# A change to a kernel

A Trainium2 kernel in raw Bass for eight cores. Each change is traced through the code before it is run; then its result is given, and at the end why.

## The inputs

From the reference program:

~~~python
D_MODEL = 1024
BATCH = 8
SEQ = 2048
DEPTH = 1
GLA_HEADS = 4
GLA_DK = 64
GLA_DV = 128
GLA_GATE_RANK = 16
GLA_GATE_NORMALIZER = 16.0
GLA_CHUNK = 64
MLA_HEADS = 8
MLA_NOPE = 64
MLA_ROPE = 32
MLA_QK = MLA_NOPE + MLA_ROPE
MLA_V = 64
MLA_Q_RANK = 256
MLA_KV_RANK = 128
ROPE_BASE = 10000.0
Q_BLOCK = 128
GLA_WIDTH = GLA_HEADS * GLA_DV
MLA_WIDTH = MLA_HEADS * MLA_V
MIX_WIDTH = GLA_WIDTH + MLA_WIDTH
IN_SPLITS = (GLA_HEADS * GLA_DK, GLA_HEADS * GLA_DK, GLA_WIDTH, GLA_WIDTH,
             GLA_GATE_RANK, GLA_GATE_RANK, MLA_Q_RANK, MLA_KV_RANK, MLA_ROPE)
IN_WIDTH = sum(IN_SPLITS)
N_GROUPS = 4
EXPERTS_PER_GROUP = 8
TOP_K_IN_GROUP = 2
D_EXPERT = 256
EPS = 1e-6
kernel_name = 'hybrid_gla_mla_hmoe_encoder_block'
def setup_inputs(seed: int = 0) -> dict:
    key = jax.random.key(seed)
    ks = jax.random.split(key, 24)
    L = DEPTH
    f32 = jnp.float32
    def nrm(k, shape, fan_in):
        return jax.random.normal(k, shape, f32) * fan_in ** -0.5
    def gain(k, shape):
        return 1.0 + 0.05 * jax.random.normal(k, shape, f32)
    def bias(k, shape):
        return 0.01 * jax.random.normal(k, shape, f32)
    return {
        'x': jax.random.normal(ks[0], (BATCH, SEQ, D_MODEL), f32),
        'positions': jnp.broadcast_to(jnp.arange(SEQ, dtype=jnp.int32)[None, :], (BATCH, SEQ)),
        'norm1_gain': gain(ks[1], (L, D_MODEL)),
        'w_in': nrm(ks[2], (L, D_MODEL, IN_WIDTH), D_MODEL),
        'gla_gk_fwd_w': nrm(ks[3], (L, GLA_GATE_RANK, GLA_HEADS * GLA_DK), GLA_GATE_RANK),
        'gla_gk_fwd_b': bias(ks[4], (L, GLA_HEADS * GLA_DK)),
        'gla_gk_bwd_w': nrm(ks[5], (L, GLA_GATE_RANK, GLA_HEADS * GLA_DK), GLA_GATE_RANK),
        'gla_gk_bwd_b': bias(ks[6], (L, GLA_HEADS * GLA_DK)),
        'gla_out_gain': gain(ks[7], (L, GLA_DV)),
        'mla_q_gain': gain(ks[8], (L, MLA_Q_RANK)),
        'mla_w_qb': nrm(ks[9], (L, MLA_Q_RANK, MLA_HEADS * MLA_QK), MLA_Q_RANK),
        'mla_kv_gain': gain(ks[10], (L, MLA_KV_RANK)),
        'mla_w_kvb': nrm(ks[11], (L, MLA_KV_RANK, MLA_HEADS * (MLA_NOPE + MLA_V)), MLA_KV_RANK),
        'q_norm_gain': gain(ks[12], (L, MLA_QK)),
        'k_norm_gain': gain(ks[13], (L, MLA_QK)),
        'w_out': nrm(ks[14], (L, MIX_WIDTH, D_MODEL), MIX_WIDTH),
        'norm2_gain': gain(ks[15], (L, D_MODEL)),
        'w_router_group': nrm(ks[16], (L, D_MODEL, N_GROUPS), D_MODEL),
        'b_router_group': bias(ks[17], (L, N_GROUPS)),
        'w_router_expert': nrm(ks[18], (L, D_MODEL, N_GROUPS * EXPERTS_PER_GROUP), D_MODEL),
        'b_router_expert': bias(ks[19], (L, N_GROUPS * EXPERTS_PER_GROUP)),
        'w_expert_gate': nrm(ks[20], (L, N_GROUPS, EXPERTS_PER_GROUP, D_MODEL, D_EXPERT), D_MODEL),
        'w_expert_up': nrm(ks[21], (L, N_GROUPS, EXPERTS_PER_GROUP, D_MODEL, D_EXPERT), D_MODEL),
        'w_expert_down': nrm(ks[22], (L, N_GROUPS, EXPERTS_PER_GROUP, D_EXPERT, D_MODEL), D_EXPERT),
    }
~~~

## The kernel

This version passes the check below. Parts that the changes do not touch are left out, as marked.

~~~python
import contextlib
import math
import numpy as np
import ml_dtypes
import concourse.bass as bass
import concourse.mybir as mybir
from concourse.bass_utils import run_bass_kernel_spmd
F32 = mybir.dt.float32
BF16 = mybir.dt.bfloat16
I32 = mybir.dt.int32
ALU = mybir.AluOpType
AF = mybir.ActivationFunctionType
AX = mybir.AxisListType
S_LEN = 2048
D = 1024
NT = 16
EPS = 1e-6
PI = math.pi
HT = 96
CAP = 2 * HT
HROW = D
HW = HROW // 2
# ... lines 23 to 28 left out
class Op:
    __slots__ = ("eng", "fn", "deps", "signal", "sig", "dma", "dsem", "dval", "alld", "n", "seg", "idx", "nbytes", "tag", "raw")
class Sched:
    ENGS = ("pe", "act", "dve", "pool", "sp")
    def __init__(self, nc, n_dma_sems=None):
        self.nc = nc
        self.ops = {e: [] for e in self.ENGS}
        self.n_dma_sems = dict(n_dma_sems or {"pool": 64, "sp": 24, "act": 8, "dve": 8, "pe": 8})
# ... lines 37 to 41 left out
        self.seg = 0
        self.nops = 0
        self.noresched = set()
# ... lines 45 to 58 left out
    def alias(self, new_names, old_names):
        if self.stopped:
            return
        for nn in new_names:
            tn = self.t(nn)
            for on in old_names:
                to = self.t(on)
                if to.w is not None:
                    tn.r.append(to.w)
                tn.r.extend(to.r)
# ... lines 69 to 82 left out
    def op(self, eng, fn, reads=(), writes=(), dma=False, n=64, nbytes=0, raw=False, after=()):
# ... lines 84 to 88 left out
        o.nbytes = nbytes
        o.seg = self.seg
# ... lines 91 to 94 left out
        o.dma = dma
# ... lines 96 to 98 left out
        reads = self._tl(reads)
        writes = self._tl(writes)
# ... lines 101 to 120 left out
        reads = list(dict.fromkeys(reads))
# ... lines 122 to 143 left out
        if dma:
            self.dma_count[eng] += 1
            self.dma_since_barrier.append(o)
# ... lines 147 to 160 left out
    def reschedule(self):
# ... lines 162 to 171 left out
        for sg in sorted(segs):
# ... lines 173 to 203 left out
            while left:
                best = None
                for e in self.ENGS:
# ... lines 207 to 212 left out
                    for o in rl:
                        st = max(rtime[id(o)], ef)
# ... lines 215 to 221 left out
                st, o = best
                e = o.eng
                ready[e].remove(o)
                d = self._dur(o)
# ... lines 226 to 232 stand in the diff
                for u in users.get(id(o), ()):
# ... lines 234 to 238 left out
        self.ops = new
    def emit(self, es, final_wait_ops=()):
# ... lines 241 to 243 left out
        sems = {e: es.enter_context(nc.semaphore("s_" + e)) for e in self.ENGS}
        dsems = {e: [es.enter_context(nc.semaphore("d_%s_%d" % (e, i)))
# ... lines 246 to 261 left out
        for e in self.ENGS:
            ops = self.ops[e]
# ... lines 264 to 322 left out
def bcast_ap(ap, pattern):
    return bass.AP(ap.tensor, ap.offset, [list(ap.ap[0])] + [list(p) for p in pattern])
def build(debug=False, stop_after=None):
    nc = bass.Bass("TRN2", target_bir_lowering=False)
    dr = lambda n, s, dt=F32: nc.dram_tensor(n, list(s), dt, kind="ExternalInput")
    x_d = dr("x", [S_LEN, D])
    pos_d = dr("pos", [128, NT], I32)
    g1_d = dr("norm1_gain", [1, D])
    win_d = dr("w_in", [D, 1984])
    gkf_w = dr("gla_gk_fwd_w", [16, 256])
    gkf_b = dr("gla_gk_fwd_b", [1, 256])
    gkb_w = dr("gla_gk_bwd_w", [16, 256])
    gkb_b = dr("gla_gk_bwd_b", [1, 256])
    go_d = dr("gla_out_gain", [128, 1])
    gqa_d = dr("mla_q_gain", [1, 256])
    wqb_d = dr("mla_w_qb", [256, 768])
    gkva_d = dr("mla_kv_gain", [1, 128])
    wkvb_d = dr("mla_w_kvb", [128, 1024])
    gqn_d = dr("q_norm_gain", [1, 96])
    gkn_d = dr("k_norm_gain", [1, 96])
# ... lines 343 to 351 left out
    invf_d = dr("c_invf", [128, 32])
    tri_d = dr("c_tri", [128, 128], BF16)
    rtc_d = dr("c_route", [128, 128])
    lrb_d = dr("c_lrbias", [64, 1])
# ... lines 356 to 366 left out
    S = Sched(nc)
    A = Alloc(nc)
    op = S.op
    final_ops = []
    with contextlib.ExitStack() as es:
        PW = [es.enter_context(nc.psum_tensor("pb%d" % i, [128, 1024], F32)) for i in range(4)]
        PWb = [p.bitcast(BF16) for p in PW]
        P = [PW[i // 2][:, (i % 2) * 512:(i % 2) * 512 + 512] for i in range(8)]
        Pb = [PWb[i // 2][:, (i % 2) * 1024:(i % 2) * 1024 + 1024] for i in range(8)]
        PN = ["P%d" % i for i in range(8)]
# ... lines 377 to 381 left out
        def dma(q, out, in_, reads=(), writes=(), **kw):
            return op(q, lambda e: e.dma_start(out=out, in_=in_, **kw), reads=reads, writes=writes, dma=True,
                      nbytes=fsz(out) * 4 * 128)
        def act(out, in_, func, reads, writes, **kw):
            return op("act", lambda e: e.activation(out=out, in_=in_, func=func, **kw), reads=reads, writes=writes,
                      n=fsz(out))
# ... lines 388 to 390 left out
        def tt(eng, out, in0, in1, o, reads, writes):
            return op(eng, lambda e: e.tensor_tensor(out=out, in0=in0, in1=in1, op=o), reads=reads, writes=writes,
                      n=fsz(out))
        def ts(eng, out, in0, s1, s2, o0, o1, reads, writes):
            if o1 is None:
                return op(eng, lambda e: e.tensor_scalar(out=out, in0=in0, scalar1=s1, scalar2=None, op0=o0),
                          reads=reads, writes=writes, n=fsz(out))
            return op(eng, lambda e: e.tensor_scalar(out=out, in0=in0, scalar1=s1, scalar2=s2, op0=o0, op1=o1),
                      reads=reads, writes=writes, n=fsz(out))
        def stt(out, in0, sc, in1, o0, o1, reads, writes):
            return op("dve", lambda e: e.scalar_tensor_tensor(out=out, in0=in0, scalar=sc, in1=in1, op0=o0, op1=o1),
                      reads=reads, writes=writes, n=fsz(out))
        def mm(out, lhsT, rhs, start, stop, reads, writes):
            return op("pe", lambda e: e.matmul(out, lhsT=lhsT, rhs=rhs, start=start, stop=stop),
                      reads=reads, writes=writes, n=fsz(rhs) * (4 if rhs.dtype == F32 else 1))
        def tr(out, in_, ident, reads, writes):
            return op("pe", lambda e: e.transpose(out=out, in_=in_, identity=ident), reads=reads, writes=writes, n=128)
        def cp(eng, out, in_, reads, writes):
            if eng == "act":
                return act(out, in_, AF.Copy, reads, writes)
            return op(eng, lambda e: e.tensor_copy(out=out, in_=in_), reads=reads, writes=writes, n=fsz(out))
        def memset(eng, ap, val, writes):
            return op(eng, lambda e: e.memset(ap, val), writes=writes, n=fsz(ap))
        def bcast_row(dram, n):
            return bass.AP(dram, 0, [[0, 128], [1, n]])
# ... lines 416 to 436 left out
        mixM = A("mixM", [128, 4, S_LEN], BF16, at=M0)
        qhT = A("qhT", [128, 8, S_LEN], BF16, at=QH0)
        khT = A("khT", [128, 8, S_LEN], BF16, at=KH0)
        vA = A("vA", [128, 4, NT, 192], BF16, at=VA0)
        rp = region(WKP, SB_END)
        gout = rp("gout", [128, 1], F32)
# ... lines 443 to 446 left out
        hT = R("hT", [128, 8, 1024], BF16)
# ... lines 448 to 450 left out
        wg = R("w_in_gla", [128, 8, 1568], BF16)
        wlr = R("wlr", [128, 8, 64], BF16)
        cs = R("cs", [128, NT, 64], F32)
        gqa = R("gqa", [128, 384], F32)
        gqk = R("gqkr", [128, 2, 32], F32)
        gcol = R("gcol", [128, 2], F32)
        st1 = R("st1", [128, 8], F32)
        invf = R("invf", [128, 32], F32)
        posi = R("posi", [128, NT], I32)
        posf = R("posf", [128, NT], F32)
        lrb = R("lrb", [64, 1], F32)
# ... lines 462 to 465 left out
        ab = [R("ab%d" % i, [128, 384], BF16) for i in range(2)]
        abT = [R("abT%d" % i, [128, 3, 128], BF16) for i in range(2)]
        sqn = R("sqn", [128, 16, 96], BF16)
        rg = [R("rg%d" % i, [128, 16, 32], F32) for i in range(2)]
        rg2 = R("rg2", [128, 16, 48], F32)
        rb = R("rb", [128, 16, 32], F32)
        qkf = [R("qkf%d" % i, [128, 16, 96], BF16) for i in range(2)]
        MR = region(M0, QH0)
# ... lines 474 to 476 left out
        lrst = MR("lrst", [64, 512], F32)
        pad0 = MR("pad0", [HT, HW], F32)
        waug = MR("waug", [64, 512], F32)
# ... lines 480 to 490 left out
        def stage_piece(after=()):
            if npc[0] >= 32 * NPC:
                return
            e_ = ORDER[npc[0] // NPC]
            c_ = npc[0] % NPC
            npc[0] += 1
            op("pool", lambda e: e.dma_start(out=wbf[e_ * 128:(e_ + 1) * 128, c_ * PCW:(c_ + 1) * PCW],
                                             in_=bass.AP(wexp_d, e_ * 128 * 6144 + c_ * PCW, [[6144, 128], [1, PCW]])),
               writes=["wbf%d_%d" % (e_, c_)], dma=True, nbytes=PCW * 4 * 128, after=after)
            S.dma_since_barrier.pop()
        S.noresched.add(S.seg)
        dma("sp", xt[0][:, :], x_d[0:128, :], writes=["xt0"])
# ... lines 503 to 531 stand in the diff
        dma("pool", wrbf[:, 4:36], wre_d[:, :], writes=["wrbf"])
        dma("pool", wobf[:, :], wout_d[:, :], writes=["wobf"])
        S.dma_since_barrier = S.dma_since_barrier[:-3]
# ... lines 535 to 566 left out
        def st_A1(t):
# ... lines 568 to 570 left out
            sI = "A%d" % i
# ... lines 572 to 582 left out
        def st_E1a(t):
            i = t % 2
            sI = "_%d" % i
# ... lines 586 to 588 left out
            act(sqjb[:, 256:384], P[0][:, 256:384], AF.Square, ["P0"], ["stqA" + sI],
                accum_out=stq[i][:, 1:2], scale=SQ2)
# ... lines 591 to 599 stand in the diff
            p1v = Pb[0][:, 0:384].rearrange("p (c n) -> p c n", c=3)
# ... lines 601 to 605 left out
        def st_E2(t):
            i = t % 2
            sI = "_%d" % i
# ... lines 609 to 634 left out
        def st_Lr(t):
            i = t % 2
# ... lines 637 to 645 stand in the diff
            tt("pool", rb[:, :, :], rg2[:, :, 16:48], c2, ALU.mult, ["rg2", "cs"], ["rb"])
            tt("pool", qkf[i][:, :, 64:96], rg[i][:, :, :], rb[:, :, :], ALU.add, ["rg" + sI, "rb"], ["qkf" + sI])
        def st_Lt(t, half):
            i = t % 2
            sI = "_%d" % i
            tsl = slice(t * 128, (t + 1) * 128)
            p6v = Pb[1][:, :].rearrange("p (h n) -> p h n", h=8)
# ... lines 653 to 662 stand in the diff
            hn = "hT_%d" % (g % 2)
            bk = 6 + nst["b"] % 2
            nst["b"] += 1
            if kind == "v":
                t = 4 * g + idx
                for kc in range(8):
                    mm(P[bk][:, :], hT[:, kc, hslot(t)], wg[:, kc, 512:1024], kc == 0, kc == 7, [hn, "wg"], [PN[bk]])
# ... lines 670 to 675 stand in the diff
                    lhsT = wg[:, kc, idx * 128:(idx + 1) * 128]
                elif kind == "k":
                    lhsT = wg[:, kc, 256 + idx * 128:256 + (idx + 1) * 128]
                elif kind == "g":
                    lhsT = wg[:, kc, 1024 + idx * 128:1024 + (idx + 1) * 128]
# ... lines 681 to 687 stand in the diff
                if kind == "q":
                    ts("dve", qkst[u][:, :], P[bk][:, :], 0.125, None, ALU.mult, None, [PN[bk]], ["qkst%d" % u])
                else:
# ... lines 691 to 708 stand in the diff
            def has(k):
# ... lines 710 to 732 left out
            while bq:
# ... lines 734 to 742 stand in the diff
            if i == 0:
                op("sp", lambda e: e.dma_start(out=bass.AP(hbuf, 32 * S_LEN * HW, [[HW, HT], [1, HW]]), in_=pad0[:, :]),
                   reads=["pad0"], writes=["hpre0"], dma=True, nbytes=HT * HW * 4, after=after)
                S.dma_since_barrier.pop()
            s_, g_ = divmod(i, 4)
            op("sp", lambda e: e.dma_start(out=bass.AP(hbuf, g_ * 8 * S_LEN * HW + s_ * HT * HW, [[HW, HT], [S_LEN * HW, 8], [1, HW]]),
                                           in_=bcast_ap(pad0[:, :], [[0, 8], [1, HW]])),
               reads=["pad0"], writes=["hpre%d" % (i + 1)], dma=True, nbytes=HT * 8 * HW * 4, after=after)
            S.dma_since_barrier.pop()
        PVf = A("PV", [128, NT, D], F32, at=W0)
        PVb = PVf.bitcast(BF16)
        kd = A("kd", [128, NT, 512], BF16, at=KD0)
# ... lines 755 to 757 left out
        dec = R("dec", [128, 4, 32], F32)
# ... lines 759 to 766 left out
        smask = R("smask", [128, QW], BF16)
# ... lines 768 to 773 stand in the diff
        memset("pool", smask[:, :], 1.0, ["smask"])
# ... lines 775 to 791 left out
        def d1_iter(itd):
            hp, r_ = divmod(itd, 8)
            qd, d_ = divmod(r_, 2)
            dh = d_ * 2 + hp
# ... lines 796 to 799 left out
            qv = PVf[:, 4 * qd:4 * qd + 4, 768:896]
# ... lines 801 to 807 stand in the diff
            Es, esn = EbL[cnt["e"] % 2], "Eb%d" % (cnt["e"] % 2)
# ... lines 809 to 850 left out
        Sst = [A("Sst%d" % i, [128, 32, 128], BF16, at=(KH0, KH0 + 8 * K1, QH0, QH0 + 8 * K1)[i]) for i in range(4)]
        Sf = [[A("Sf%d_%d" % (i, v), [128, 128], F32, at=D1A + i * 1024 + v * 512) for v in range(2)] for i in range(4)]
# ... lines 853 to 865 stand in the diff
                n = step if d_ == 0 else 31 - step
# ... lines 867 to 884 stand in the diff
        for h in range(8):
            even = (h % 2 == 0)
            vrows = slice(0, 64) if even else slice(64, 128)
# ... lines 888 to 896 stand in the diff
                        sgsp[idx * 512:(idx + 1) * 512, :].rearrange("(g p) n -> p g n", p=128),
                        reads=["sgsp%d" % idx], writes=["sgT"])
            for qg in range(4):
# ... lines 900 to 917 left out
                op("dve", lambda e, vrows=vrows, srows=srows, ob=ob: e.reciprocal(out=rcb[vrows, :], in_=P[ob][srows, :]),
                   reads=[PN[ob]], writes=["rcb"], n=2500)
# ... lines 920 to 927 stand in the diff
                    d2_step(2 * (it - 16))
# ... lines 929 to 932 left out
        S.barrier()
        ER = region(KH0 + 16 * K1, VA0)
        xt2 = [ER("xt2_%d" % i, [128, D], F32) for i in range(2)]
# ... lines 936 to 938 left out
        NHB = 8
        X = PVf
        hbF = A("hb2", [128, NHB, HW], F32, at=HB0)
        hb2 = hbF.bitcast(BF16)
        WR_ = region(WK0, WK0 + 8 * K1)
        smb = [WR_("smb%d" % i, [128, 2, 2, 128], BF16) for i in range(2)]
# ... lines 945 to 947 left out
        VR = region(VA0 + 16 * K1, VA0 + 24 * K1)
        sqj2 = VR("sqj2", [128, D], BF16)
        onesf = VR("onesf", [128, 128], F32)
        masks = VR("masks", [128, 256], BF16)
# ... lines 952 to 991 left out
        NRING = len(ring_at)
        wsl = [A("wsl%d" % i, [128, 6144], BF16, at=ring_at[i]) for i in range(NRING)]
        def load_w(i):
            e_ = ORDER[i]
            s_ = i % NRING
# ... lines 997 to 1017 left out
        nload = [0]
# ... lines 1019 to 1039 stand in the diff
                ov = P[obk][:, 0:256].rearrange("p (a n) -> p a n", a=2)
                for hp in range(2):
                    h = hp * 2 + par
                    vt = PVb[:, t, 1536 + h * 128:1664 + h * 128]
                    mm(ov[:, hp, :], vt, smb[par][:, hp, 0, :], True, False, ["vtok", "smb%d" % par], [PN[obk]])
                    mm(ov[:, hp, :], vt, smb[par][:, hp, 1, :], False, False, ["vtok", "smb%d" % par], [PN[obk]])
                    for d_ in range(2):
                        dh = d_ * 2 + hp
                        for c in range(2):
                            n = t * 2 + c
                            cb = pcol(d_, hp, "qb") + c * 64
# ... lines 1051 to 1090 stand in the diff
        def route(q):
# ... lines 1092 to 1097 left out
            wc8 = bcast_ap(rtc[:, 4:12], [[0, 4], [1, 8]])
# ... lines 1099 to 1113 stand in the diff
                mn = n_("m1") if eq is eq1 else n_("m2")
                red(mx[u][:, :], src[u][:, :, :], ALU.max, [sn], [mn])
                tt("dve", c8[u][:, :, :], src[u][:, :, :], bl(mx[u][:, :], 8), ALU.is_equal, [sn, mn], [n_("c8")])
# ... lines 1117 to 1149 stand in the diff
                b = (4 * q + j) % NHB
# ... lines 1151 to 1165 stand in the diff
        cp("dve", cntF[:, :], P[7][:, 0:32], ["P7"], ["cntF"])
# ... lines 1167 to 1187 left out
        NHS, NXT, NY = 4, 3, 2
# ... lines 1189 to 1297 left out
        def tail_pool(e, wait_op):
            n0 = has_over(e, wait_op)
            with e.If(n0 > 0):
# ... lines 1301 to 1306 left out
                with e.Fori(0, n):
                    grab(e, f_["idx"])
                    e.indirect_dma_start(out=fhF[:, :], out_offset=None, in_=hbuf[:, :],
                                         in_offset=bass.IndirectOffsetOnAxis(ap=fI[0:HT, 0:1], axis=0)).then_inc(f_["ld3"], 16)
                    for c in range(3):
                        e.indirect_dma_start(out=fw[:, c * 2048:(c + 1) * 2048], out_offset=None, in_=wexp_d[:, :],
                                             in_offset=bass.IndirectOffsetOnAxis(ap=fI[:, 1 + c:2 + c], axis=0)).then_inc(f_["ld%d" % c], 16)
# ... lines 1314 to 1454 left out
        S.emit(es, final_wait_ops=final_ops)
# ... lines 1456 to 1463 left out
    masks = np.concatenate([mf, mb], axis=1).astype(ml_dtypes.bfloat16)
# ... lines 1465 to 1467 left out
    invf = np.broadcast_to(np.concatenate([invf_hi, invf_lo])[None, :], (128, 32)).copy()
# ... lines 1469 to 1476 left out
    lrb = np.zeros((64, 1), np.float32)
    lrb[16, 0] = 1.0
# ... lines 1479 to 1521 left out
~~~

## The check

Each version is built for the chip and then run in the instruction-level simulator with its race detector on. The run must end, and the outputs must be finite and agree with the reference within bounds. A version can fail by a data race, a semaphore race, a deadlock, NaN or inf, wrong values, a read of memory that it has not written, or a refusal by the build. The simulator fills memory that was never written with NaN and refuses most reads of bytes that still belong to an earlier tile. The race detector takes semaphore waits and drains, with what follows from them, as order. Queue order serves between TensorE's matmuls and transposes, except in the row-tile case below; on another engine it does not order a compute instruction's write after an earlier compute instruction's read, whatever the distance. It also counts as data races, when nothing orders them, two engines on one PSUM bank and 32-partition quadrant, reads included; two matmuls from different row tiles of one tiling mode into one bank and quadrant; and two Pool instructions in which different Q7 cores both read or both write the same 16 partitions, the cores being counted from each operand's start partition. A wait on an engine's compute instruction covers its earlier compute instructions. Most reads of SBUF or PSUM bytes last written under another tensor's name are refused, padding included.

## Change 1, to the kernel above

~~~diff
--- before.py
+++ after.py
@@ -226,7 +226,7 @@
                 efree[e] = st + d
                 fin = st + d
                 if o.dma:
-                    fin = st + 2000.0 + o.nbytes / 150.0
+                    fin = st + 6000.0 + o.nbytes / 100.0
                 done[id(o)] = fin
                 new[e].append(o)
                 left -= 1
@@ -503,29 +503,30 @@
         dma("sp", ident[:, :], ident_d[:, :], writes=["ident"])
         dma("sp", g1[:, :], bcast_row(g1_d, D), writes=["g1"])
         dma("sp", xt[1][:, :], x_d[128:256, :], writes=["xt1"])
-        dma("act", posi[:, :], pos_d[:, :], writes=["posi"])
-        dma("act", invf[:, :], invf_d[:, :], writes=["invf"])
+        dma("sp", posi[:, :], pos_d[:, :], writes=["posi"])
+        dma("sp", invf[:, :], invf_d[:, :], writes=["invf"])
         memset("pool", gcol[:, :], 1.0, ["gcol"])
+        memset("pool", waug[:, :], 0.0, ["waug"])
+        memset("pool", wlr[:, :, :], 0.0, ["wlr"])
         dma("pool", wm[:, :, :], win_d.ap()[:, 1568:1984].rearrange("(c p) n -> p c n", p=128), writes=["wm"])
         dma("pool", wqb[:, :, :], wqb_d.ap().rearrange("(c p) n -> p c n", p=128), writes=["wqb"])
         dma("pool", wkvb[:, :], wkvb_d[:, :], writes=["wkvb"])
         dma("pool", wg[:, :, :], win_d.ap()[:, 0:1568].rearrange("(c p) n -> p c n", p=128), writes=["wg"])
-        memset("pool", wlr[:, :, :], 0.0, ["wlr"])
-        dma("pool", wlr[:, :, 0:16], win_d.ap()[:, 1536:1552].rearrange("(c p) n -> p c n", p=128), reads=["wlr"], writes=["wlr"])
-        dma("pool", wlr[:, :, 32:48], win_d.ap()[:, 1552:1568].rearrange("(c p) n -> p c n", p=128), reads=["wlr"], writes=["wlr"])
-        dma("act", gqa[:, 0:256], bcast_row(gqa_d, 256), writes=["gqa"])
-        dma("act", gqa[:, 256:384], bcast_row(gkva_d, 128), writes=["gqa"])
-        dma("act", gqk[:, 0, :], bass.AP(gqn_d, 64, [[0, 128], [1, 32]]), writes=["gqk"])
-        dma("act", gqk[:, 1, :], bass.AP(gkn_d, 64, [[0, 128], [1, 32]]), writes=["gqk"])
-        dma("act", gcol[0:64, 0:1], bass.AP(gqn_d, 0, [[1, 64], [1, 1]]), reads=["gcol"], writes=["gcol"])
-        dma("act", gcol[0:64, 1:2], bass.AP(gkn_d, 0, [[1, 64], [1, 1]]), reads=["gcol"], writes=["gcol"])
-        dma("act", lrb[:, :], lrb_d[:, :], writes=["lrb"])
-        dma("act", gout[:, :], go_d[:, :], writes=["gout"])
-        memset("pool", waug[:, :], 0.0, ["waug"])
-        dma("act", waug[0:16, 0:256], gkf_w[:, :], reads=["waug"], writes=["waug"])
-        dma("act", waug[16:17, 0:256], gkf_b[:, :], reads=["waug"], writes=["waug"])
-        dma("act", waug[16:17, 256:512], gkb_b[:, :], reads=["waug"], writes=["waug"])
-        dma("act", waug[32:48, 256:512], gkb_w[:, :], reads=["waug"], writes=["waug"])
+        dma("pool", wlr[:, :, 0:16], win_d.ap()[:, 1536:1552].rearrange("(c p) n -> p c n", p=128), reads=["wlr"], writes=["wlra"])
+        dma("pool", wlr[:, :, 32:48], win_d.ap()[:, 1552:1568].rearrange("(c p) n -> p c n", p=128), reads=["wlr"], writes=["wlrb"])
+        dma("sp", gqa[:, 0:256], bcast_row(gqa_d, 256), writes=["gqaq"])
+        dma("sp", gqa[:, 256:384], bcast_row(gkva_d, 128), writes=["gqak"])
+        dma("sp", gqk[:, 0, :], bass.AP(gqn_d, 64, [[0, 128], [1, 32]]), writes=["gqkq"])
+        dma("sp", gqk[:, 1, :], bass.AP(gkn_d, 64, [[0, 128], [1, 32]]), writes=["gqkk"])
+        dma("sp", gcol[0:64, 0:1], bass.AP(gqn_d, 0, [[1, 64], [1, 1]]), reads=["gcol"], writes=["gcolq"])
+        dma("sp", gcol[0:64, 1:2], bass.AP(gkn_d, 0, [[1, 64], [1, 1]]), reads=["gcol"], writes=["gcolk"])
+        def late_consts():
+            dma("sp", lrb[:, :], lrb_d[:, :], writes=["lrb"])
+            dma("sp", gout[:, :], go_d[:, :], writes=["gout"])
+            dma("sp", waug[0:16, 0:256], gkf_w[:, :], reads=["waug"], writes=["waug0"])
+            dma("sp", waug[16:17, 0:256], gkf_b[:, :], reads=["waug"], writes=["waug1"])
+            dma("sp", waug[16:17, 256:512], gkb_b[:, :], reads=["waug"], writes=["waug2"])
+            dma("sp", waug[32:48, 256:512], gkb_w[:, :], reads=["waug"], writes=["waug3"])
         memset("pool", vA[:, :, :, 64:128], 1.0, ["vA1"])
         memset("pool", pad0[:, :], 0.0, ["pad0"])
         dma("pool", wrbf[:, 0:4], wrg_d[:, :], writes=["wrbf"])
@@ -591,9 +592,9 @@
             rsqrt_act(stq[i][:, 2:4], stq[i][:, 0:2], 256, ["stqA" + sI], ["stqB" + sI])
             cp("act", krr[i][:, :], P[0][:, 384:416], ["P0"], ["krr" + sI])
             stt(ab[i][:, 0:256], P[0][:, 0:256], stq[i][:, 2:3], gqa[:, 0:256], ALU.mult, ALU.mult,
-                ["P0", "stqB" + sI, "gqa"], ["ab" + sI])
+                ["P0", "stqB" + sI, "gqaq", "gqak"], ["ab" + sI])
             stt(ab[i][:, 256:384], P[0][:, 256:384], stq[i][:, 3:4], gqa[:, 256:384], ALU.mult, ALU.mult,
-                ["P0", "stqB" + sI, "gqa"], ["ab" + sI])
+                ["P0", "stqB" + sI, "gqaq", "gqak"], ["ab" + sI])
         def st_E1b(t):
             i = t % 2
             sI = "_%d" % i
@@ -637,9 +638,9 @@
             sI = "_%d" % i
             k2 = lambda a: a.rearrange("p (k h) d -> p k h d", k=2)
             tt("pool", k2(rg2[:, :, 0:32]), k2(rg[i][:, :, :]), bcast_ap(gqk[:, 0, :], [[32, 2], [0, 8], [1, 32]]), ALU.mult,
-               ["rg" + sI, "gqk"], ["rg2"])
+               ["rg" + sI, "gqkq", "gqkk"], ["rg2"])
             tt("pool", k2(rg2[:, :, 32:48]), k2(rg[i][:, :, 0:16]), bcast_ap(gqk[:, 0, :], [[32, 2], [0, 8], [1, 16]]), ALU.mult,
-               ["rg" + sI, "gqk"], ["rg2"])
+               ["rg" + sI, "gqkq", "gqkk"], ["rg2"])
             c1 = bcast_ap(cs[:, t, 0:32], [[0, 16], [1, 32]])
             c2 = bcast_ap(cs[:, t, 32:64], [[0, 16], [1, 32]])
             tt("pool", rg[i][:, :, :], rg2[:, :, 0:32], c1, ALU.mult, ["rg2", "cs"], ["rg" + sI])
@@ -653,10 +654,10 @@
             for h in range(8):
                 tr(p6v[0:96, h, :], qkf[i][:, 8 * half + h, :], ident[:, :], ["qkf" + sI, "ident"], ["P1"])
             if half == 0:
-                ts("dve", qhT[0:96, :, tsl], p6v[0:96, :, :], gcol[0:96, 0:1], None, ALU.mult, None, ["P1", "gcol"],
+                ts("dve", qhT[0:96, :, tsl], p6v[0:96, :, :], gcol[0:96, 0:1], None, ALU.mult, None, ["P1", "gcolq", "gcol"],
                    ["qhT_%d" % (t // 4)])
             else:
-                act(khT[0:96, :, tsl], p6v[0:96, :, :], AF.Identity, ["P1", "gcol"], ["khT"], scale=gcol[0:96, 1:2])
+                act(khT[0:96, :, tsl], p6v[0:96, :, :], AF.Identity, ["P1", "gcolk", "gcol"], ["khT"], scale=gcol[0:96, 1:2])
         nst = {"qk": 0, "sg": 0, "b": 0}
         def b2_block(g, kind, idx):
             gs = slice((g % 2) * 512, (g % 2) * 512 + 512)
@@ -670,6 +671,7 @@
                 st_ = vst[t % 2]
                 cp("dve", st_[:, :], P[bk][:, :], [PN[bk]], ["vst%d" % (t % 2)])
                 dma("sp", vsp[t * 128:(t + 1) * 128, :], st_[:, :], reads=["vst%d" % (t % 2)], writes=["vsp%d" % t])
+                S.dma_since_barrier.pop()
                 return
             for kc in range(8):
                 if kind == "q":
@@ -681,7 +683,7 @@
                 else:
                     lhsT = wlr[:, kc, :]
                 mrows = 64 if kind == "lr" else 128
-                mm(P[bk][0:mrows, :], lhsT, hT[:, kc, gs], kc == 0, kc == 7, [hn, "wg", "wlr"], [PN[bk]])
+                mm(P[bk][0:mrows, :], lhsT, hT[:, kc, gs], kc == 0, kc == 7, [hn, "wg", "wlra", "wlrb"], [PN[bk]])
             if kind in ("q", "k"):
                 u = nst["qk"] % 3
                 nst["qk"] += 1
@@ -691,18 +693,22 @@
                     cp("dve", qkst[u][:, :], P[bk][:, :], [PN[bk]], ["qkst%d" % u])
                 r0 = ((idx * 4 + g) * 2 + (0 if kind == "q" else 1)) * 128
                 dma("sp", qksp[r0:r0 + 128, :], qkst[u][:, :], reads=["qkst%d" % u], writes=["qksp%s%d%d" % (kind, idx, g)])
+                S.dma_since_barrier.pop()
             elif kind == "g":
                 u = nst["sg"] % 2
                 nst["sg"] += 1
                 act(sgst[u][:, :], P[bk][:, :], AF.Silu, [PN[bk]], ["sgst%d" % u])
                 r0 = (idx * 4 + g) * 128
                 dma("sp", sgsp[r0:r0 + 128, :], sgst[u][:, :], reads=["sgst%d" % u], writes=["sgsp%d" % idx])
+                S.dma_since_barrier.pop()
             else:
                 act(lrst[:, :], P[bk][0:64, :], AF.Identity, [PN[bk], "lrb"], ["lrst"], bias=lrb[:, :])
                 dma("sp", lrsp[g * 64:(g + 1) * 64, :], lrst[:, :], reads=["lrst"], writes=["lrsp%d" % g])
+                S.dma_since_barrier.pop()
         B2Q = [[("k", 0), ("k", 1), ("q", 0)], [("q", 1), ("v", 0), ("v", 1)], [("v", 2), ("v", 3), ("lr", 0)],
                [("g", 0), ("g", 1), ("g", 2), ("g", 3)]]
         st_A1(0)
+        late_consts()
         st_A1(1)
         rope_tables()
         for step in range(NT + 5):
@@ -734,9 +740,9 @@
                 b2_block(*bq.pop(0))
             if has(1):
                 st_E1b(step - 1)
-            if step >= 2:
-                stage_piece()
-                stage_piece()
+            if step >= 1:
+                for _ in range(4):
+                    stage_piece()
         S.barrier()
         NPAD = 8
         def pad_piece(i, after):
@@ -768,6 +774,7 @@
         kdT = R("kdT", [128, QW], BF16)
         MR = region(M0 + 8 * K1, M0 + 12 * K1)
         lrw = [MR("lrw%d" % i, [64, QW], F32) for i in range(2)]
+        S.alias(["lrw0", "lrw1"], ["sgst0", "sgst1", "lrst"])
         PCOL = {}
         for i, nm in enumerate([(d_, hp, k_) for d_ in (0, 1) for hp in (0, 1) for k_ in ("qr", "kr", "qb")]):
             PCOL[nm] = i * 128
@@ -801,7 +808,7 @@
             kv = PVf[:, 4 * qd:4 * qd + 4, 896:1024]
             li = hp * 4 + qd
             mm(P[6][:, :], waug[0:64, dh * 128:(dh + 1) * 128], lrw[li % 2][0:64, :], True, True,
-               ["waug", "lrw%d" % (li % 2)], ["P6"])
+               ["waug0", "waug1", "waug2", "waug3", "lrw%d" % (li % 2)], ["P6"])
             if d_ == 1 and li + 2 < 8:
                 lr_load(li + 2)
             cnt["e"] += 1
@@ -853,13 +860,13 @@
         sgT = A("sgT", [128, 4, S_LEN], BF16, at=VA0)
         wo = A("wo", [128, 8, D], BF16, at=KD0)
         def d2_begin():
-            S.alias(["Sf%s%d_%d" % (u, i, v) for u in "AB" for i in range(4) for v in range(2)], ["G0", "G1"])
+            S.alias(["SfA%d_%d" % (i, v) for i in range(4) for v in range(2)], ["G0", "G1"])
             S.alias(["SstA%d" % i for i in range(4)], ["khT", "qhT_0", "qhT_1", "qhT_2", "qhT_3"])
             S.alias(["vtok"], ["qw%d" % q for q in range(4)] + ["kw%d" % q for q in range(4)])
             dma("sp", PVb[:, :, 1536:2048], vsp.ap().rearrange("(t p) n -> p t n", p=128), reads=["vsp%d" % t for t in range(NT)],
                 writes=["vtok"])
             for dh in range(4):
-                memset("pool", Sf[dh][0][:, :], 0.0, ["SfA%d_0" % dh, "SfB%d_0" % dh])
+                memset("pool", Sf[dh][0][:, :], 0.0, ["SfA%d_0" % dh])
         def d2_step(step):
             for dh in range(4):
                 d_, hp = divmod(dh, 2)
@@ -867,18 +874,16 @@
                 t, c = divmod(n, 2)
                 rows = slice(c * 64, (c + 1) * 64)
                 sv = step % 2
-                cp("pool", Sst[dh][:, n, :], Sf[dh][sv][:, :], ["SfA%d_%d" % (dh, sv), "SfB%d_%d" % (dh, sv)], ["SstA%d" % dh])
+                cp("pool", Sst[dh][:, n, :], Sf[dh][sv][:, :], ["SfA%d_%d" % (dh, sv)], ["SstA%d" % dh])
                 if step == 31:
                     continue
                 pbk = 6 + dh // 2
                 co = (dh % 2) * 256
-                mm(P[pbk][:, co:co + 256], kd[rows, t, dh * 128:(dh + 1) * 128], PVb[rows, t, 1536 + hp * 256:1792 + hp * 256],
-                   True, True, ["kd", "vtok"], [PN[pbk]])
-                for u, nm in ((0, "SfA%d" % dh), (1, "SfB%d" % dh)):
-                    pr_ = slice(u * 64, u * 64 + 64)
-                    stt(Sf[dh][1 - sv][pr_, :], Sf[dh][sv][pr_, :], dec[pr_, dh, n:n + 1],
-                        P[pbk][pr_, co + u * 128:co + u * 128 + 128],
-                        ALU.mult, ALU.add, ["%s_%d" % (nm, sv), "dec", PN[pbk]], ["%s_%d" % (nm, 1 - sv)])
+                for u in range(2):
+                    mm(P[pbk][u * 64:u * 64 + 64, co:co + 128], kd[rows, t, dh * 128 + u * 64:dh * 128 + u * 64 + 64],
+                       PVb[rows, t, 1536 + (hp * 2 + u) * 128:1664 + (hp * 2 + u) * 128], True, True, ["kd", "vtok"], [PN[pbk]])
+                stt(Sf[dh][1 - sv][:, :], Sf[dh][sv][:, :], dec[:, dh, n:n + 1], P[pbk][:, co:co + 128],
+                    ALU.mult, ALU.add, ["SfA%d_%d" % (dh, sv), "dec", PN[pbk]], ["SfA%d_%d" % (dh, 1 - sv)])
         S.alias(["mixM_0", "mixM_1"], ["qkst%d" % i for i in range(3)] + ["vst0", "vst1"])
         scale = 96 ** -0.5
         it = 0
@@ -888,9 +893,10 @@
             srows = slice(64, 128) if even else slice(0, 64)
             vo = 0 if even else 64
             if h == 4:
-                S.alias(["mixM_2", "mixM_3"], ["lrw0", "lrw1", "waug", "pad0"])
+                S.alias(["mixM_2"], ["lrw0", "lrw1"])
                 d2_begin()
             if h == 6:
+                S.alias(["mixM_3"], ["waug0", "waug1", "waug2", "waug3", "pad0"])
                 S.alias(["sgT"], ["vA%d" % t for t in range(NT)] + ["vA1"])
                 for idx in range(4):
                     dma("sp", sgT[:, idx, :].rearrange("p (g n) -> p g n", g=4),
@@ -920,8 +926,8 @@
                 mo = tt("dve", mixM[vrows, h // 2, qsl], P[ob][vrows, :], rcb[vrows, :], ALU.mult, [PN[ob], "rcb"], ["mixM_%d" % (h // 2)])
                 stage_piece([mo])
                 stage_piece([mo])
-                if 7 <= it < 15:
-                    pad_piece(it - 7, [mo])
+                if it >= 9 and it % 2 == 1 and it < 25:
+                    pad_piece((it - 9) // 2, [mo])
                 if it < 16:
                     d1_iter(it)
                 else:
@@ -1019,21 +1025,21 @@
         def red(out, in_, o, reads, writes):
             return op("dve", lambda e: e.tensor_reduce(out=out, in_=in_, axis=AX.X, op=o), reads=reads, writes=writes,
                       n=fsz(in_))
-        def tile_D3(t):
-            tsl = slice(t * 128, (t + 1) * 128)
+        pcol = lambda d_, hp, k_: PCOL[(d_, hp, k_)]
+        o2 = PW[1][:, :].rearrange("p (a n) -> p a n", a=2)[:, :, 0:256]
+        def d3_score(t, par):
             pvt = "PV%d" % t
-            pcol = lambda d_, hp, k_: PCOL[(d_, hp, k_)]
-            o2 = PW[1][:, :].rearrange("p (a n) -> p a n", a=2)[:, :, 0:256]
-            for par in range(2):
-                rows = slice(par * 64, (par + 1) * 64)
-                scv = P[0][:, :].rearrange("p (a b n) -> p a b n", a=2, b=2)
-                for hp in range(2):
-                    for d_ in range(2):
-                        ck, cq = pcol(d_, hp, "kr"), pcol(d_, hp, "qr")
-                        mm(scv[:, hp, d_, :], PVb[rows, t, ck:ck + 128], PVb[rows, t, cq:cq + 128], True, True, [pvt], [PN[0]])
-                mk = bcast_ap(masks[:, 0:256], [[0, 2], [1, 256]])
-                tt("dve", smb[par][:, :, :, :].rearrange("p a b n -> p a (b n)"),
-                   P[0][:, :].rearrange("p (a m) -> p a m", a=2), mk, ALU.mult, [PN[0], "masks"], ["smb%d" % par])
+            rows = slice(par * 64, (par + 1) * 64)
+            scv = P[0][:, :].rearrange("p (a b n) -> p a b n", a=2, b=2)
+            for hp in range(2):
+                for d_ in range(2):
+                    ck, cq = pcol(d_, hp, "kr"), pcol(d_, hp, "qr")
+                    mm(scv[:, hp, d_, :], PVb[rows, t, ck:ck + 128], PVb[rows, t, cq:cq + 128], True, True, [pvt], [PN[0]])
+            mk = bcast_ap(masks[:, 0:256], [[0, 2], [1, 256]])
+            tt("dve", smb[par][:, :, :, :].rearrange("p a b n -> p a (b n)"),
+               P[0][:, :].rearrange("p (a m) -> p a m", a=2), mk, ALU.mult, [PN[0], "masks"], ["smb%d" % par])
+        def d3_o(t):
+            pvt = "PV%d" % t
             for par in range(2):
                 rows = slice(par * 64, (par + 1) * 64)
                 obk = 2 + par
@@ -1051,40 +1057,46 @@
                             last = (d_ == 1 and c == 1)
                             mm(ov[:, hp, c * 64:(c + 1) * 64], Sst[dh][rows, n, :], PVb[rows, t, cb:cb + 64],
                                False, last, ["SstA%d" % dh, pvt], [PN[obk]])
-            a2 = lambda x: x[:, :].rearrange("p (a n) -> p a n", a=2)
+            S.alias(["X%d" % t], [pvt, "vtok"])
             act(a2(sqo), o2, AF.Square, ["P2", "P3"], ["sqo"])
+        a2 = lambda x: x[:, :].rearrange("p (a n) -> p a n", a=2)
+        def d3_norm(t):
+            tsl = slice(t * 128, (t + 1) * 128)
             mm(P[1][:, :], onesf[:, :], sqo[:, :], True, True, ["onesf", "sqo"], ["P1"])
             rsqrt_act(rso[:, :], P[1][:, :], 128, ["P1"], ["rso"])
             stt(a2(t1o), o2, gout[:, 0:1], a2(rso), ALU.mult, ALU.mult, ["P2", "P3", "gout", "rso"], ["t1o"])
             s0 = sgT[:, 0, tsl]
             sg4 = bass.AP(s0.tensor, s0.offset, [list(s0.ap[0]), [S_LEN, 2], [2 * S_LEN, 2], [1, 128]])
             tt("pool", sg4, t1o[:, :].rearrange("p (a b n) -> p a b n", a=2, b=2), sg4, ALU.mult, ["t1o", "sgT"], ["sgT%d" % t])
-            S.alias(["X%d" % t], [pvt, "vtok"])
-        def tile_EF(t):
+        def e_half(t, ch):
             tsl = slice(t * 128, (t + 1) * 128)
+            xn = "X%d" % t
+            pbk = 4 + ch
+            for kc in (4, 5, 6, 7, 0, 1, 2, 3):
+                lhsT = sgT[:, kc, tsl] if kc < 4 else mixM[:, kc - 4, tsl]
+                mm(P[pbk][:, :], lhsT, wo[:, kc, ch * 512:(ch + 1) * 512], kc == 4, kc == 3,
+                   (["sgT%d" % t] if kc < 4 else ["mixM_%d" % i for i in range(4)]) + ["wo"], [PN[pbk]])
+            tt("dve", X[:, t, ch * 512:(ch + 1) * 512], xt2[t % 2][:, ch * 512:(ch + 1) * 512], P[pbk][:, :], ALU.add,
+               ["xt2_%d" % (t % 2), PN[pbk]], [xn])
+        def f_norm(t):
             b = t % NHB
             xn = "X%d" % t
-            if t + 1 < NT:
-                dma("sp", xt2[(t + 1) % 2][:, :], x_d[(t + 1) * 128:(t + 2) * 128, :], writes=["xt2_%d" % ((t + 1) % 2)])
-            for ch in range(2):
-                pbk = 4 + ch
-                for kc in range(8):
-                    lhsT = sgT[:, kc, tsl] if kc < 4 else mixM[:, kc - 4, tsl]
-                    mm(P[pbk][:, :], lhsT, wo[:, kc, ch * 512:(ch + 1) * 512], kc == 0, kc == 7,
-                       ["sgT%d" % t] + ["mixM_%d" % i for i in range(4)] + ["wo"], [PN[pbk]])
-                tt("dve", X[:, t, ch * 512:(ch + 1) * 512], xt2[t % 2][:, ch * 512:(ch + 1) * 512], P[pbk][:, :], ALU.add,
-                   ["xt2_%d" % (t % 2), PN[pbk]], [xn])
+            if t + 2 < NT:
+                dma("sp", xt2[t % 2][:, :], x_d[(t + 2) * 128:(t + 3) * 128, :], writes=["xt2_%d" % (t % 2)])
             ssq = st2[:, 2 * (t % 2):2 * (t % 2) + 1]
             rs = st2[:, 4 + 2 * (t % 2):5 + 2 * (t % 2)]
             sq_ = "%d" % (t % 2)
             act(sqj2[:, :], X[:, t, :], AF.Square, [xn], ["sqj2", "ssq" + sq_], accum_out=ssq)
             rsqrt_act(rs, ssq, D, ["ssq" + sq_], ["rs" + sq_])
             stt(hb2[:, b, :], X[:, t, :], rs, g2[:, :], ALU.mult, ALU.mult, [xn, "rs" + sq_, "g2"], ["hbA%d" % b])
+        def f_tr(t):
+            b = t % NHB
             tb = 6
             pbv = Pb[tb][:, :].rearrange("p (c n) -> p c n", c=8)
             for kc in range(8):
                 tr(pbv[:, kc, :], hb2[:, b, kc * 128:(kc + 1) * 128], ident[:, :], ["hbA%d" % b, "ident"], [PN[tb]])
             cp("act", h2t[t % 2][:, :, :], pbv, [PN[tb]], ["h2t%d" % (t % 2)])
+        def f_lg(t):
             for kc in range(8):
                 mm(P[7][:, 256:292], h2t[t % 2][:, kc, :], wr[:, kc, :], kc == 0, kc == 7, ["h2t%d" % (t % 2), "wr"], ["P7"])
             tt("dve", lgA[:, t, :], P[7][:, 256:292], rbias[:, :], ALU.add, ["P7", "rbias"], ["lg%d" % (t // 4)])
@@ -1099,15 +1111,19 @@
             red(mg[u][:, :], L[:, :, 0:4], ALU.max, [lg], [n_("mg")])
             tt("dve", d4[u][:, :, :], L[:, :, 0:4], bl(mg[u][:, :], 4), ALU.subtract, [lg, n_("mg")], [n_("d4")])
             act(e4[u][:, :, :], d4[u][:, :, :], AF.Exp, [n_("d4")], [n_("e4")])
+            yield
             stt(c4[u][:, :, :], d4[u][:, :, :], 0.0, wc4, ALU.is_equal, ALU.mult, [n_("d4"), "rtc"], [n_("c4")])
             red(mx4[u][:, :], c4[u][:, :, :], ALU.max, [n_("c4")], [n_("mx4")])
             tt("dve", oh[u][:, :, :], c4[u][:, :, :], bl(mx4[u][:, :], 4), ALU.is_equal, [n_("c4"), n_("mx4")], [n_("oh")])
+            yield
             tt("dve", tmp32[u][:, :, :].rearrange("p j (g e) -> p j g e", g=4),
                L[:, :, 4:36].rearrange("p j (g e) -> p j g e", g=4),
                bcast_ap(oh[u][:, :, :], [[4, 4], [1, 4], [0, 8]]), ALU.mult, [lg, n_("oh")], [n_("tmp32")])
             red(ls[u][:, :, :], tmp32[u][:, :, :].rearrange("p j (g e) -> p j e g", g=4), ALU.add, [n_("tmp32")], [n_("ls")])
+            yield
             red(s4[u][:, :], e4[u][:, :, :], ALU.add, [n_("e4")], [n_("s4")])
             op("dve", lambda e: e.reciprocal(out=ptop[u][:, :], in_=s4[u][:, :]), reads=[n_("s4")], writes=[n_("ptop")], n=64)
+            yield
             for eq, src, mx in ((eq1, ls, m1), (eq2, ls2, m2)):
                 en = n_("eq1") if eq is eq1 else n_("eq2")
                 sn = n_("ls") if eq is eq1 else n_("ls2")
@@ -1117,33 +1133,41 @@
                 tt("dve", c8[u][:, :, :], c8[u][:, :, :], wc8, ALU.mult, [n_("c8"), "rtc"], [n_("c8")])
                 red(mx8[u][:, :], c8[u][:, :, :], ALU.max, [n_("c8")], [n_("mx8")])
                 tt("dve", eq[u][:, :, :], c8[u][:, :, :], bl(mx8[u][:, :], 8), ALU.is_equal, [n_("c8"), n_("mx8")], [en])
+                yield
                 if eq is eq1:
                     stt(ls2[u][:, :, :], eq1[u][:, :, :], -1e30, ls[u][:, :, :], ALU.mult, ALU.add, [en, n_("ls")], [n_("ls2")])
+            yield
             tt("dve", dm[u][:, :], m2[u][:, :], m1[u][:, :], ALU.subtract, [n_("m1"), n_("m2")], [n_("dm")])
             act(e2[u][:, :], dm[u][:, :], AF.Exp, [n_("dm")], [n_("e2")])
+            yield
             for k, eq in ((0, eq1), (1, eq2)):
                 tt("dve", oh32[u][:, k, :, :].rearrange("p j (g e) -> p j g e", g=4),
                    bcast_ap(eq[u][:, :, :], [[8, 4], [0, 4], [1, 8]]),
                    bcast_ap(oh[u][:, :, :], [[4, 4], [1, 4], [0, 8]]), ALU.mult,
                    [n_("eq1") if k == 0 else n_("eq2"), n_("oh")], [n_("oh32")])
             tt("dve", Ab[u][:, :, :], oh32[u][:, 0, :, :], oh32[u][:, 1, :, :], ALU.add, [n_("oh32")], [n_("Ab")])
+            yield
             for j in range(4):
                 t = 4 * q + j
                 tt("dve", AC[:, t + 1, :], AC[:, t, :], Ab[u][:, j, :], ALU.add, ["AC%d" % t, n_("Ab")], ["AC%d" % (t + 1)])
+            yield
             mm(P[7][:, 0:128], tri[:, :], Ab[u][:, :, :], True, False, ["tri", n_("Ab")], ["P7"])
             mm(P[7][:, 0:128], onesb[:, :], AC[:, 4 * q:4 * q + 4, :], False, True,
                ["onesb"] + ["AC%d" % (4 * q + j) for j in range(4)], ["P7"])
             ts("dve", den[u][:, :], e2[u][:, :], 1.0, None, ALU.add, None, [n_("e2")], [n_("den")])
             op("dve", lambda e: e.reciprocal(out=w1[u][:, :], in_=den[u][:, :]), reads=[n_("den")], writes=[n_("w1")], n=64)
             tt("dve", w2[u][:, :], e2[u][:, :], w1[u][:, :], ALU.mult, [n_("e2"), n_("w1")], [n_("w2")])
+            yield
             for k, w_ in ((0, w1), (1, w2)):
                 tt("dve", gts[:, q, k, :], w_[u][:, :], ptop[u][:, :], ALU.mult,
                    [n_("w1"), n_("w2"), n_("ptop")], ["gts%d" % q])
+            yield
             tt("dve", rk[u][:, :, :], P[7][:, 0:128].rearrange("p (j n) -> p j n", j=4),
                bcast_ap(rtc[:, 12:44], [[0, 4], [1, 32]]), ALU.add, ["P7", "rtc"], [n_("rk")])
             for k in range(2):
                 tt("dve", pr32[u][:, k, :, :], oh32[u][:, k, :, :], rk[u][:, :, :], ALU.mult, [n_("oh32"), n_("rk")],
                    [n_("pr32")])
+            yield
             red(pos[u][:, :, :], pr32[u][:, :, :, :], ALU.add, [n_("pr32")], [n_("pos")])
             cp("dve", posI[q], pos[u][:, :, :], [n_("pos")], ["posI%d" % q])
             for j in range(4):
@@ -1151,15 +1175,41 @@
                 for k in range(2):
                     idma(hbuf[:, :], posA[:, q, k, j:j + 1], hbF[:, b, :], None,
                          ["posI%d" % q, "hbA%d" % b] + ["hpre%d" % i for i in range(9)], ["hs_%d_%d" % (4 * q + j, k)])
-        for t in range(NT + 1):
-            if t < NT:
-                tile_D3(t)
-            if t >= 1:
-                tile_EF(t - 1)
-                for _ in range(2):
-                    stage_piece([S.ops["pool"][-1]])
-                if (t - 1) % 4 == 3:
-                    route((t - 1) // 4)
+        S.noresched.add(S.seg)
+        dma("sp", xt2[1][:, :], x_d[128:256, :], writes=["xt2_1"])
+        rq_ = []
+        def adv():
+            for _ in range(2):
+                if rq_ and next(rq_[0], 1) == 1:
+                    rq_.pop(0)
+        for st_ in range(NT + 5):
+            inr = lambda k: 0 <= st_ - k < NT
+            if inr(0):
+                d3_score(st_, 0)
+            if inr(1):
+                d3_norm(st_ - 1)
+            if inr(2):
+                e_half(st_ - 2, 0)
+            adv()
+            if inr(0):
+                d3_score(st_, 1)
+            adv()
+            if inr(3):
+                f_tr(st_ - 3)
+            if inr(0):
+                d3_o(st_)
+            adv()
+            if inr(2):
+                e_half(st_ - 2, 1)
+                f_norm(st_ - 2)
+            if inr(3):
+                f_lg(st_ - 3)
+            if inr(3) and (st_ - 3) % 4 == 3:
+                rq_.append(route((st_ - 3) // 4))
+            adv()
+            stage_piece()
+        while rq_:
+            adv()
         for i in range(NRING):
             load_w(i)
         mm(P[7][:, 0:32], onesb[:, :], AC[:, NT, :], True, True, ["onesb", "AC%d" % NT], ["P7"])
~~~

### Trace

1. Hunks in order.
- `reschedule`: the DMA cost estimate becomes 6000 + nbytes/100.
- Constants: the act-queue loads move to sp. `waug` and `wlr` memsets move earlier. New names are `wlra/b`, `gqaq/k`, `gqkq/k`, `gcolq/k` and `waug0..3`; `late_consts()` runs after `st_A1(0)`.
- Readers are renamed in E1a, Lr, Lt, b2 and d1.
- Spill stores (vsp, qksp, sgsp, lrsp) are popped from `dma_since_barrier`.
- Four stage pieces run per step from step 1.
- `lrw0/1` get an alias.
- d2: two 64x64 matmuls and one stt on all 128 partitions; the `SfB` names go.
- The mixM_2/3 aliases are split, and pad pieces run at odd `it`.
- Last phase: software pipeline over banks 0-7, `route` as a generator, `noresched`.

2. Cost estimate. It only feeds `fin`, hence the chosen order. Dependencies are attached at `op()` time and `ready` lists follow them. Any order so built keeps the recorded edges.

3. Constants. `memset("pool", wlr...)` writes `wlr`; both DMAs have `reads=["wlr"]` and write columns 0:16 and 32:48. The lr matmul reads `wlra`, `wlrb`, so it follows both DMAs and, through them, the memset of the other columns. The memset remains ahead of the DMAs in program order.
`waug`: the memset precedes `late_consts()`, and four disjoint rectangles follow with `reads=["waug"]`. The d1 matmul reads `waug0..3`, covering all 64 rows. `gcol`: `ts` reads `gcolq` and `gcol`, `act` reads `gcolk` and `gcol`; rows 64:96 come from the memset. `gqa` and `gqk` have both halves named in every printed reader. `lrb` is first used by an lr block inside the step loop, after `late_consts()`. The slice `[:-3]` still drops wrbf, wrbf, wobf, since the late constants are issued afterwards.

4. Popped spill stores. Each `pop()` directly follows its own `dma`, so it removes that store. The barrier no longer waits for it. Who reuses the source bytes?
`MR` begins at M0. The visible tail is lrst 2 KiB, pad0 2 KiB (512 fp32), waug 2 KiB. With qkst/vst in mixM_0/1 (8 KiB), sgst and lrst belong to M0+8..12 KiB, pad0 and waug to 12..16 KiB; this matches the alias lists, though the qkst, vst and sgst allocation lines are left out.
`lrw` is placed at M0+8..12 KiB and now has `S.alias(["lrw0","lrw1"], ["sgst0","sgst1","lrst"])`. `alias` copies the old reads, so a load into lrw waits for the spill DMAs. The qkst/vst bytes are next written as mixM_0/1, whose alias was already present.
DRAM side: vtok reads every `vsp%d` and sgT reads `sgsp%d`; four stores share each `sgsp` name and are chained by the write name. The qw/kw/lrw loads' read lists are left out. Nothing printed loses a needed edge.

5. Stage pieces. Steps 1..20 give 80, attention 32*2 = 64, the last loop 21: 165 against the former 38+64+32 = 134. The guard `npc[0] >= 32 * NPC` stops extras, and more pieces than before are available. Pool's semaphore list of 64 now wraps in the first phase; the totals show it already wrapped later. The reuse code is left out, and no printed line makes the earlier wrap different.

6. mixM aliases. `it` = 4h + qg. waug is last read at d1 `it` = 15 (h = 3). mixM_2 is written at h = 4, 5; its bytes are lrw's, so `["lrw0","lrw1"]` suffices, and sgst/lrst are ordered transitively through the lrw loads. mixM_3 is written at h = 6, 7.
Pad pieces: odd `it` 9, 11, ..., 23 give i = 0..7, so hpre0..8 all exist. The last is at `it` = 23, h = 5. The alias from `pad0` at h = 6 is taken afterwards and includes all nine pad reads. Is `it < 25` one too far? `it` = 24 is even, so no piece falls after the alias.

7. d2 arithmetic. Formerly the output rows u*64.. used columns co+u*128... Now `P[pbk][u*64:u*64+64, co:co+128]` takes kd columns dh*128+u*64 and value columns 1536+(hp*2+u)*128, which equals 1536+hp*256+u*128. The same products land on the same partitions. The stt reads one PSUM and one SBUF tensor, both starting at partition 0, with `dec[:, dh, n:n+1]`. `Sst[dh][rows...]` later sees the same data.
Both matmuls start: the Trainium skill on PSUM says `first_mm` clears bank × quadrants written, here quadrants 0-1 and 2-3, so neither disturbs the other, and each is a single-matmul group.

8. d2 row tiles. At step 0, dh 0 uses rows 0:64 into bank 6; at step 1, rows 64:128 into bank 6. Can these overlap? dh 1 of step 0 writes `P6` only after dh 0's stt, and step 1's dh 0 writes `P6` only after dh 1's stt, which waited for its matmuls. A semaphore chain through DVE separates row tiles. Bank 7 has n = 31-step: step 0 uses rows 64:128 and the same chain holds. The u pair shares a row tile and differs only in column tile. stt waits for the u = 1 matmul, which covers u = 0. Step 31 writes only Sst. `SfA%d_0` is memset whole before the first cp; `SfA%d_1` is written whole at step 0.

9. Pipeline, steps 0, 1, 2, 3. Step 0: score(0,0), score(0,1), o(0). Step 1: score(1,0), norm(0), score(1,1), o(1). norm(0) reads P2/P3 and sqo before o(1) overwrites them in recorded order. Step 2: e_half(0,0), e_half(0,1), f_norm(0). Step 3: f_tr(0), f_lg(0). Last: st_ = 18 has f_lg(15) and adds route 3; steps 19, 20 drain it.
Bank 0 alternates row tiles par 0/1, each separated by the mask `tt` reading P0. Banks 2 and 3 each keep one 64-row tile.
`a2` is defined after `d3_o` but before any call.

10. X and inputs. `S.alias(["X%d" % t], [pvt, "vtok"])` follows all tile-t reads; X is written two steps later. xt2_0's first load is not in the diff; the former loop loaded only t+1, so tile 0 had to be loaded in a left-out line. xt2_1 is loaded before the loop, and f_norm(t) loads x[t+2] after both halves read xt2[t%2]. e_half starts at kc = 4 and stops at kc = 3, with all eight between.

11. P7 sharing. f_lg uses columns 256:292, route 0:128. Route's two matmuls have no yield between them, so no start splits the group. Even if f_lg started before the `rk` read, only bits would be cleared, bytes at 0:128 stay. Name `P7` orders the accesses. Even if `rk` read behind a later f_lg, it would wait for that one, which covers the earlier matmuls.

12. Route timing. Thirteen yields need 14 `next` calls. Route 0, added at st_ = 6, gets 2, then 8 at step 7, and ends in step 8. Route 1 is added at 10, so only one is live. `next(..., 1)` gives None on a yield and 1 at the end, so the pop is right. Scatters of t = 0..3 are recorded in step 8; f_norm(8), which reuses hb2 slot 0, comes at step 10. For q = 3 the drain precedes the count matmul. Lambdas close over each generator's own `u`.

13. Weighing. No printed line loses a needed edge or a value. The riskiest access is the lrw load over sgst/lrst after a barrier that no longer waits for their stores; the new `S.alias(["lrw0","lrw1"], ...)` closes it. Second is the d2 row-tile switch in banks 6/7, closed by the P6/P7 stt chain. Residual risk lies in left-out readers of old names. The forecast is a pass.

Verdict before the run: it passes the check (chance of passing: 84 in 100).

### Result

The version passed the check. It also gave the right result on a Trainium2 chip.

## Why change 1 passed

A near version failed with a data race:

~~~text
RaceCondition: Single-core race (core 0)
WRITE(mixM_2_44) without proper synchronization with prior op READ(pad0_52_94) that updates d_sp_20 to 80, but this WRITE only waited on d_sp_20 >= 64. The prior op is SDMA packets on HWDGE queue of SP (qSPDynamicHW) engines 0,1,2,3,4,5,6,7,8,9,10,11,12,13,14,15 (#116 on engine 0).
Prior Instruction I-13786 :  SP DMACopy out=[dt.float32@h2_rows_set+16826368:[[512, 96], [1048576, 8], [1, 512]]] in=[dt.float32@pad0_52_94_set:[[512, 96], [0, 8], [1, 512]]] queue=qSPDynamicHW mode=Copy oob_is_err=True cce_op=AluOpType.bypass single_packet=False ant_dge_precooked=True  update:S[d_sp_20]+=16
[cut]
~~~

From that version to this one (the hunks that bear on the fault; 8 others are left out):

~~~diff
--- before.py
+++ after.py
@@ -895,7 +895,7 @@
             if h == 4:
                 S.alias(["mixM_2"], ["lrw0", "lrw1"])
-                S.alias(["mixM_3"], ["waug0", "waug1", "waug2", "waug3", "pad0"])
                 d2_begin()
             if h == 6:
+                S.alias(["mixM_3"], ["waug0", "waug1", "waug2", "waug3", "pad0"])
                 S.alias(["sgT"], ["vA%d" % t for t in range(NT)] + ["vA1"])
                 for idx in range(4):
~~~

The easiest place to break is the reuse of `pad0`'s bytes by `mixM_3`. `alias` copies the readers recorded when it is called (`tn.r.extend(to.r)`); later readers get no edge.

The kernel before the change issued all pad pieces at `7 <= it < 15`, so an alias at `h == 4` (`it` = 16) caught them. The change moves the pieces to odd `it` 9 to 23. At `it` = 16 only i = 0..3 exist; i = 4..7 follow at 17, 19, 21 and 23. This version takes `S.alias(["mixM_3"], ["waug0", "waug1", "waug2", "waug3", "pad0"])` at `h == 6`, `it` = 24, after all eight pieces and before the first `mixM_3` write.

The near version took it at `h == 4` and raced: a write to the mixM tensor against a DMA read of pad0 on SP. The wait was for `d_sp_20 >= 64`, while that read brings it to 80. The printed output offset 16826368 equals 2·8·1048576 + 96·512, so g_ = 2, s_ = 1, i = 6, `it` = 21: a piece issued after that alias. The `yield`/`adv` hunks do not touch these buffers. The deciding rule is the code's `alias`; the message confirms the missing wait.

The trace in hindsight. The forecast was right. Step 6 decided it: the last pad piece at `it` = 23 comes before the alias at `h == 6`. Step 13 ranked the lrw load as the riskiest access; the near run shows that the pad0 reuse was a real one.

Step 3 is false in "covering all 64 rows": the four waug DMAs touch rows 0:16, 16 and 32:48, 33 rows; the memset fills the rest.

Step 9 is false in "Banks 2 and 3 each keep one 64-row tile": each also takes four matmuls with `vt = PVb[:, t, ...]` over all 128 rows, beside eight 64-row ones.

Steps 4, 5 and 10 leaned on left-out lines (staging offsets, semaphore reuse, first xt2 load); the pass shows no fault there.

To carry over. When reads of a buffer are moved later and ordering comes from an alias that snapshots the readers recorded so far, check that the alias call still follows the last such read and precedes the first write of the new owner.
